# A change to a kernel

A Trainium2 kernel in raw Bass. Each change is traced through the code before it is run; then its result is given, and at the end why.

## The inputs

From the reference program:

~~~python
D_MODEL = 2048
BATCH = 1
SEQ = 256
DEPTH = 1
HG_HEADS = 16
HG_KDIM = 128
HG_VDIM = D_MODEL // HG_HEADS
HG_FDIM = HG_HEADS * HG_KDIM
HG_VWIDTH = HG_HEADS * HG_VDIM
HG_CHUNK = 64
MLA_HEADS = 16
Q_LORA = 512
KV_LORA = 512
QK_NOPE = 128
QK_ROPE = 64
V_DIM = 128
QK_DIM = QK_NOPE + QK_ROPE
ROPE_THETA = 10000.0
ATTN_BLOCK = 128
FF_MULT = 256
D_FF = ((8 * D_MODEL + 3 * FF_MULT - 1) // (3 * FF_MULT)) * FF_MULT
N_MOD = 6
EPS = 1e-6
IN_SIZES = (HG_FDIM, HG_FDIM, HG_VWIDTH, HG_VWIDTH,
            Q_LORA, KV_LORA, QK_ROPE,
            D_MODEL, D_MODEL)
IN_WIDTH = sum(IN_SIZES)
kernel_name = "hybrid_hgrn2_mla_swiglu_sandwich_adaln"
_drawn_inputs = setup_inputs
def setup_inputs(seed: int = 0) -> dict:
    key = jax.random.key(seed)
    ks = jax.random.split(key, 24)
    f32 = jnp.float32
    def nrm(k, shape, scale):
        return jax.random.normal(k, shape, f32) * scale
    def gain(k, shape):
        return 1.0 + 0.02 * jax.random.normal(k, shape, f32)
    L = DEPTH
    x = jax.random.normal(ks[0], (BATCH, SEQ, D_MODEL), f32)
    c = jax.random.normal(ks[1], (BATCH, D_MODEL), f32)
    offset = jax.random.randint(ks[2], (BATCH, 1), 0, 4096, dtype=jnp.int32)
    positions = (jnp.arange(SEQ, dtype=jnp.int32)[None, :] + offset).astype(jnp.int32)
    return {
        "x": x,
        "c": c,
        "positions": positions,
        "w_ada": nrm(ks[3], (L, D_MODEL, N_MOD * D_MODEL), 0.5 * D_MODEL ** -0.5),
        "b_ada": nrm(ks[4], (L, N_MOD * D_MODEL), 0.01),
        "g_pre_mix": gain(ks[5], (L, D_MODEL)),
        "w_in": nrm(ks[6], (L, D_MODEL, IN_WIDTH), D_MODEL ** -0.5),
        "lb_logits": nrm(ks[7], (DEPTH + 1, HG_FDIM), 0.1),
        "g_hg_out": gain(ks[8], (L, HG_VDIM)),
        "w_o_hg": nrm(ks[9], (L, HG_VWIDTH, D_MODEL), HG_VWIDTH ** -0.5),
        "g_q_lora": gain(ks[10], (L, Q_LORA)),
        "w_uq": nrm(ks[11], (L, Q_LORA, MLA_HEADS * QK_DIM), Q_LORA ** -0.5),
        "g_kv_lora": gain(ks[12], (L, KV_LORA)),
        "w_ukv": nrm(ks[13], (L, KV_LORA, MLA_HEADS * (QK_NOPE + V_DIM)), KV_LORA ** -0.5),
        "w_o_mla": nrm(ks[14], (L, MLA_HEADS * V_DIM, D_MODEL), (MLA_HEADS * V_DIM) ** -0.5),
        "w_out": nrm(ks[15], (L, D_MODEL, D_MODEL), D_MODEL ** -0.5),
        "g_post_mix": gain(ks[16], (L, D_MODEL)),
        "g_pre_ffn": gain(ks[17], (L, D_MODEL)),
        "w_gate_up": nrm(ks[18], (L, D_MODEL, 2 * D_FF), D_MODEL ** -0.5),
        "w_down": nrm(ks[19], (L, D_FF, D_MODEL), D_FF ** -0.5),
        "g_post_ffn": gain(ks[20], (L, D_MODEL)),
    }
def setup_inputs(seed=0):
    import zlib
    import numpy as np
    out = dict(_drawn_inputs(seed))
    spreads = {}
    factors = {'b_ada': 3.388,
     'g_pre_mix': 7.182,
     'lb_logits': 8.0,
     'g_hg_out': 8.0,
     'g_q_lora': 8.0,
     'g_kv_lora': 8.0,
     'g_post_mix': 8.0,
     'g_pre_ffn': 21.473,
     'g_post_ffn': 34.071}
    for name, (base, spread) in spreads.items():
        noise = np.random.default_rng([zlib.crc32(name.encode()), seed]).standard_normal(out[name].shape)
        drawn = base * np.exp(spread * noise) if base else spread * noise
        out[name] = __import__('jax').numpy.asarray(drawn.astype(out[name].dtype))
    for name, factor in factors.items():
        out[name] = (out[name] * factor).astype(out[name].dtype)
    return out
~~~

## The kernel

This version passes the check below. Parts that the changes do not touch are left out, as marked.

~~~python
from contextlib import ExitStack
import concourse.bass as bass
from concourse import mybir
F32 = mybir.dt.float32
F32R = mybir.dt.float32r
I32 = mybir.dt.int32
U8 = mybir.dt.uint8
ACT = mybir.ActivationFunctionType
ALU = mybir.AluOpType
AX = mybir.AxisListType
P = 128
TT = 2
T = TT * P
D = 2048
KD = D // P
NW = 512
KC = 2
GD = D // NW
CD = KD // KC
HPG = NW // P
# ... lines 21 to 25 left out
CR = NW // P // KC
# ... lines 27 to 31 left out
RING = 4
AHEAD = RING - 1
# ... lines 34 to 56 left out
class Place:
    def __init__(self, chunk, group, chunks=0, groups=0, i=0):
        self.chunk, self.group, self.chunks, self.groups, self.i = chunk, group, chunks, groups, i
    def slot(self, c):
        return (self.chunk + c) % RING
    def turn(self, c):
        return (self.chunk + c) // RING + self.i * (self.chunks // RING)
    def through(self, c):
        return self.i * self.chunks + (self.chunk + c + 1)
    def pair(self, g):
        return (self.group + g) % 2
    def starts(self, c):
        return self.chunks == 0 and self.chunk + c < RING
    def fresh(self, g):
        return self.groups == 0 and self.group + g < 2
    def freed(self, g):
        return self.i * (self.groups // 2) + (self.group + g) // 2
def build(nc, x, vectors, consts, masks, positions, ada0, ada1, ada2, ga_bias, post_rows, w_start, w_kr, w_uqn, w_uqr, w_uk, w_uv, w_hf,
          w_hq, w_hi, w_hg, w_omla, w_ohg, w_out, w_gate, w_up, w_down, out):
    ctx = ExitStack()
    with ctx:
        def sb(name, shape, dt=F32):
            return ctx.enter_context(nc.sbuf_tensor(name, shape, dt))
        raw = sb("raw", [P, RING, KC * NW])
        whi = sb("whi", [P, RING, KC * NW], F32R)
        wlo = sb("wlo", [P, RING, KC * NW], F32R)
        ada_raw = sb("ada_raw", [P, 2, KC * NW])
        ada_acc = sb("ada_acc", [P, ADA_W])
        hT_hi = sb("hT_hi", [P, KD, T], F32R)
        hT_lo = sb("hT_lo", [P, KD, T], F32R)
# ... lines 87 to 94 left out
        yb, ya = gate[:, 0], gate[:, 1]
        x2 = att[:]
        stage = sb("stage", [P, TT, NW])
        side = sb("side", [P, TT, NW])
# ... lines 99 to 101 left out
        dec = sb("dec", [P, 2, 2 * HPG * P])
# ... lines 103 to 119 left out
        stat = sb("stat", [P, 40])
        sums = sb("sums", [P, TT, GD])
        ident = con[:, K_ID:K_ID + P]
        ones = con[:, K_ONE:K_ONE + P]
        PS = ctx.enter_context(nc.psum_tensor("PS", [P, 8, NW], F32))
        XA, XB = 4, 6
# ... lines 126 to 129 left out
        post_gain = [mixed[:, i] for i in range(2)]
# ... lines 131 to 137 left out
        all_dec = dec[:].rearrange("p a b -> p (a b)")
# ... lines 139 to 159 left out
        def pairs(t, kp):
            return t[:, 2 * kp:2 * kp + 2, :].rearrange("p k t -> p (k t)")
# ... lines 162 to 168 left out
        def sig(name):
            if name not in sems:
                sems[name] = ctx.enter_context(nc.semaphore(name))
            return sems[name]
        raw_loaded = [sig(f"raw_loaded{s}") for s in range(RING)]
        ada_loaded = [sig(f"ada_loaded{s}") for s in range(ADA_SLOTS)]
        pair_free = [sig("pair_free0"), sig("pair_free1")]
        hi_ready, lo_ready, multiplied = sig("hi_ready"), sig("lo_ready"), sig("multiplied")
# ... lines 177 to 183 left out
        def freed_by(p, groups):
            return (groups - p + 1) // 2
# ... lines 186 to 196 left out
        N_ST = GD * CD
        B_OH, G_OH = B_OM + N_ST, G_OM + GD
        B_OUT, G_OUT = B_OH + N_ST, G_OH + GD
        B_FF, G_FF = B_OUT + N_ST, G_OUT + GD
# ... lines 201 to 213 left out
        E_UP, E_DOWN, E_LAST = CD, 2 * CD, F_N
# ... lines 215 to 228 left out
        KP = KD // 2
        HALF = KP // 2
        def row_bank(u):
            return (XB, XB + 1, 2 * place_tail.pair(I_HI), 2 * place_tail.pair(I_HI) + 1)[u] if u < HALF else XA + u % 2 if u < KP else XA + u % 4
        def row_home(u):
            stage_i, kp = divmod(u, KP)
            if stage_i == 0:
                return (rT_hi, rT_lo, kp) if kp < HALF else (hT_hi, hT_lo, kp)
            if stage_i == 1:
                return (hT_hi, hT_lo, kp) if kp < HALF else (rT_hi, rT_lo, kp - HALF)
            return (hT_hi, hT_lo, (kp + HALF) % KP)
        def row_freed(u):
            stage_i, kp = divmod(u, KP)
            if stage_i == 0:
                return place_lead.through(T_HF - 1) + (NG - 1) * T_N if kp < HALF else place_tail.through(T_UQ - 1)
# ... lines 244 to 249 stand in the diff
            sp.dma_start(vec[:], vectors).then_inc(sig("vectors_loaded"), 16)
            sp.dma_start(pos[:], positions).then_inc(sig("positions_loaded"), 16)
            sp.dma_start(con[:], consts).then_inc(sig("constants_loaded"), 16)
            def load_ada0(a):
                if a >= ADA_SLOTS:
                    sp.wait_ge(ada_step, a - ADA_SLOTS + 1)
                sp.dma_start(ada0_slot[a % ADA_SLOTS], ada0[a]).then_inc(ada_loaded[a % ADA_SLOTS], 16)
            sp.dma_start(yb, x).then_inc(sig("x_loaded"), 16)
            for a in range(KD):
                load_ada0(a)
            def load(pl, c, src, width=NW):
                if not pl.starts(c):
                    sp.wait_ge(lo_ready, pl.through(c) - RING)
                sp.dma_start(raw[:, pl.slot(c), 0:KC * width], src).then_inc(raw_loaded[pl.slot(c)], 16)
# ... lines 264 to 303 left out
            for pl, w, steps, first in ((place_om, w_omla, ADA_OM, S_OM), (place_oh, w_ohg, ADA_OH, S_OH)):
                for c in range(N_ST):
# ... lines 306 to 308 left out
                    if pl is place_oh and c == CD:
                        sp.wait_ge(sig("rows_transposed"), KP)
                        sp.dma_start(x2, x).then_inc(sig("x_again"), 16)
            for c in range(N_ST):
                load(place_out, c, w_out[c // CD, c % CD])
                if c == CD:
                    sp.wait_ge(sig("rows_transposed"), 3 * KP)
                    sp.dma_start(last_sum, ga_bias).then_inc(sig("bias_loaded"), 16)
                    sp.dma_start(post_gain[1], post_rows).then_inc(sig("rows_loaded"), 16)
            first = Place(B_FF, G_FF)
# ... lines 319 to 346 left out
            for tt in range(TT):
                for h in range(2):
                    sp.wait_ge(sig("x_final"), tt * GD + 2 * h + 2)
                    cols = slice(h * 2 * NW, (h + 1) * 2 * NW)
                    sp.dma_start(out[:, tt, cols], x2[:, tt, cols]).then_inc(sig("stored"), 16)
            sp.wait_ge(sig("stored"), 16 * TT * 2)
        @block.scalar
        def _(act):
            def high(pl, c, width=NW):
                act.wait_ge(raw_loaded[pl.slot(c)], (pl.turn(c) + 1) * 16)
                if not pl.starts(c):
                    act.wait_ge(multiplied, pl.through(c) - RING)
                w = KC * width
                nc.scalar.activation(whi[:, pl.slot(c), 0:w], raw[:, pl.slot(c), 0:w], ACT.Copy)\
                  .then_inc(hi_ready, 1)
            def from_pair(pl, g, c, dst, func=ACT.Copy, free=True, done=None):
                act.wait_ge(multiplied, pl.through(c))
                p = pl.pair(g)
                i = nc.scalar.activation(dst, banks(2 * p), func)
                i.then_inc(pair_free[p] if free else sig(done), 1)
            def square_sum(src, junk, to):
                return nc.scalar.activation(junk, src, ACT.Square, accum_out=to)
# ... lines 369 to 376 left out
            for tt in range(TT):
                if tt:
                    act.wait_ge(sig("x_squared"), tt)
                square_sum(yb[:, tt], gate[:, 1, tt], stat[:, tt:tt + 1]).then_inc(sig("x_squared"), 1)
# ... lines 381 to 384 left out
            for kp in range(KD // 2):
                act.wait_ge(sig("x_transposed"), kp + 1)
                nc.scalar.activation(xT[:, kp], PS[:, kp % 4, :], ACT.Copy).then_inc(sig("xT_copied"), 1)
            pl = place_c()
            def scale_quarter(n):
                act.wait_ge(sig("scale_h_ready"), n + 1)
                for kp in range(n * KP_Q, (n + 1) * KP_Q):
# ... lines 392 to 397 left out
                    nc.scalar.activation(pairs(hT_hi, kp), xT[:, kp], ACT.Copy).then_inc(sig("h_high"), 1)
            def summed(j):
                g = (PH - 1) * SG + j
                act.wait_ge(pair_free[pl.pair(g)], pl.freed(g) + 1)
# ... lines 402 to 440 left out
            nc.scalar.activation(krT[:].rearrange("p v t -> p (v t)"), PS[:, XA, :], ACT.Copy).then_inc(sig("krT_copied"), 1)
            gate_sigmoid(2 * GD - 1)
            def rows_high(u):
                hi, _, kp = row_home(u)
                act.wait_ge(sig("rows_transposed"), u + 1)
                act.wait_ge(multiplied, row_freed(u))
                gain = vec[:, C_GHG:C_GHG + 1] if u // KP == 1 else 1.0
                nc.scalar.activation(pairs(hi, kp), PS[:, row_bank(u), :], ACT.Copy, scale=gain).then_inc(sig("rows_high"), 1)
            def recur(pl, t, g):
# ... lines 450 to 455 left out
                if t == 4:
                    act.wait_ge(sig("hq_transposed"), g + 1)
                    nc.scalar.activation(qT[:], by_tile(XA), ACT.Sigmoid).then_inc(sig("q_sigmoid"), 1)
# ... lines 459 to 470 left out
                if t == DECAY[-1] + 1:
                    act.wait_ge(sig("cross_scored"), g + 1)
                    nc.scalar.activation(pTx, by_tile(XB)[:, HPG:], ACT.Copy).then_inc(sig("cross_copied"), 1)
                if t == T_UQ + 2:
                    from_pair(pl, I_HG, T_UQ - 1, side[:], ACT.Sigmoid, False, "og_sigmoid")
                if t == T_OSQ:
                    act.wait_ge(sig("o_summed"), g + 1)
                    nc.scalar.activation(dec[:, 0, :], flat_banks(XB), ACT.Square).then_inc(sig("o_squared"), 1)
            def attention(pl, t, g, back):
# ... lines 480 to 483 left out
                if t == 24:
                    act.wait_ge(sig("q_transposed"), g + 1)
                    nc.scalar.activation(qT[:], by_tile(XA), ACT.Copy).then_inc(sig("qT_copied"), 1)
# ... lines 487 to 489 left out
                if t == 27:
                    act.wait_ge(sig("k_transposed"), g + 1)
                    nc.scalar.activation(kT[:], by_tile(XB), ACT.Copy).then_inc(sig("kT_copied"), 1)
# ... lines 493 to 496 left out
                if t == 30:
                    act.wait_ge(sig("scored"), g + 1)
                    nc.scalar.activation(prob[:, :, 1, :], by_tile(XB)[:, 0:HPG], ACT.Copy).then_inc(sig("scores_copied"), 1)
                if t == 32:
                    act.wait_ge(sig("max_ready"), g + 1)
                    for h in range(HPG):
                        for tt in range(TT):
                            cols = prob[:, h, tt:1 + 2 * tt, :]
                            at = tt * HPG + h
                            nc.scalar.activation(cols, cols, ACT.Exp, bias=stat[:, 16 + at:17 + at], scale=SCALE,
                                                 accum_out=stat[:, 24 + at:25 + at]).then_inc(sig("exps"), 1)
                if t == 35:
                    act.wait_ge(sig("p_transposed"), g + 1)
                    nc.scalar.activation(pT[:], by_tile(XA), ACT.Copy).then_inc(sig("p_copied"), 1)
                    nc.scalar.activation(pTx, by_tile(XB)[:, 0:HPG], ACT.Copy).then_inc(sig("p_copied"), 1)
# ... lines 512 to 545 left out
            for c in range(N_ST):
                high(place_oh, c)
                for u in {15: (16, 17), 23: (18, 19), 31: (20, 21)}.get(c, ()):
                    rows_high(u)
            pl = place_out
            def copy_gain(which):
                act.wait_ge(sig("gain_spread"), which + 1)
                for i in range(2):
                    nc.scalar.activation(post_gain[which][:, i * 2 * NW:(i + 1) * 2 * NW], flat_banks(XA + 2 * i), ACT.Copy)\
                      .then_inc(sig("gain_copied"), 1)
            def square_out(j):
                act.wait_ge(multiplied, pl.through((j + 1) * CD - 1))
                for tt in range(TT):
                    if j or tt:
                        act.wait_ge(sig("y_squared"), j * TT + tt)
# ... lines 561 to 567 stand in the diff
                    rows_high(22)
                    rows_high(23)
                if i == 2 and j:
# ... lines 571 to 597 stand in the diff
            for c in range(CD, CD + 3):
                high(first, c)
            from_pair(first, 0, CD - 1, stage[:], ACT.Sigmoid, False, "ff_sigmoid")
            for c in range(CD + 3, 2 * CD):
                high(first, c)
            with act.Fori(1, NF - 1) as n:
                pl = place_ff(n)
                for c in range(7):
                    high(pl, c)
                hidden_high(n)
                for c in range(7, CD + 3):
                    high(pl, c)
                from_pair(pl, 0, CD - 1, stage[:], ACT.Sigmoid, False, "ff_sigmoid")
                for c in range(CD + 3, F_N):
                    high(pl, c)
            pl = place_end
            for c in range(E_LAST + GD * CR):
                high(pl, c)
# ... lines 616 to 624 left out
            for n in range(2):
                p = pl.pair(2 + GD + n)
                act.wait_ge(pair_free[p], pl.freed(2 + GD + n) + 1)
# ... lines 628 to 635 left out
        def _(pool):
            def power(src, width, name, count=0):
                pool.wait_ge(sig(name + "_mean"), count + 1)
                nc.gpsimd.tensor_tensor(src, src, con[:, K_POW:K_POW + width], ALU.pow)\
                  .then_inc(sig(name + "_rsqrt"), 1)
            pool.wait_ge(sig("constants_loaded"), 16)
            power(stat[:, 0:TT], TT, "trunk")
            for j in range(2):
                power(stat[:, 4 + 2 * j:6 + 2 * j], TT, "c", j)
            pool.wait_ge(sig("kr_multiplied"), 1)
            with pool.Fori(0, NG) as g:
                for L in range(len(LEVELS) + 1):
                    if L == 0:
                        pool.wait_ge(sig("b_ready"), g * 8 + 8)
                    if L >= 2:
# ... lines 651 to 663 stand in the diff
                p = pl.pair(g)
                for c in range(a, b):
                    if c == 0 and not pl.fresh(g):
                        pe.wait_ge(pair_free[p], pl.freed(g))
                    pe.wait_ge(lo_ready, pl.through(c0 + c))
                    s = pl.slot(c0 + c)
                    for tt in range(TT):
                        for k in range(KC):
                            kt = kt0 + c * KC + k
                            tok = slice(tt * P, (tt + 1) * P)
                            cols = slice(k * width, (k + 1) * width)
                            o = PS[:, 2 * p + tt, 0:width]
                            start, stop = c == 0 and k == 0, c == n - 1 and k == KC - 1
                            nc.tensor.matmul(o, hi[:, kt, tok], whi[:, s, cols], start=start, stop=False)
                            nc.tensor.matmul(o, hi[:, kt, tok], wlo[:, s, cols], start=False, stop=False)
                            last = nc.tensor.matmul(o, lo[:, kt, tok], whi[:, s, cols], start=False, stop=stop)
                    last.then_inc(multiplied, 1)
# ... lines 681 to 693 left out
            def attend():
                for h in range(HPG):
                    cols = slice(h * P, (h + 1) * P)
# ... lines 697 to 714 left out
            def sum_quarter(q):
                pe.wait_ge(ada_step, KD * (q + 1))
                sum_rows(quarter_sum[q % 2], XA, q * (ADA_W // P)).then_inc(sig("ada0_summed"), 1)
            def kr_multiply():
                pe.wait_ge(sig("kr_loaded"), 16)
                for tt in range(TT):
                    for k in range(KD):
                        o = PS[:, XB + tt, 0:ROPE]
                        at = (k % 2) * T + tt * P
# ... lines 724 to 728 left out
            for n in range(PH):
                for j in range(SG):
# ... lines 731 to 736 left out
                    if n == PH - 1:
                        if j == 3:
                            kr_multiply()
                        if j == 4:
                            pe.wait_ge(sig("c_normed"), TT)
                            transpose_group(stage, XA).then_inc(sig("c_transposed"), 1)
                        if j == 6:
                            pe.wait_ge(sig("kr_rotated"), 1)
                            pe.wait_ge(sig("c_normed"), 2 * TT)
                            transpose_group(side, XB).then_inc(sig("c_transposed"), 1)
# ... lines 747 to 777 left out
            def recur(pl, t, g):
                if t == 1:
                    pe.wait_ge(pair_free[pl.pair(-1)], pl.freed(-1) + 1)
                    pe.wait_ge(sig("mods_read"), g + 1)
                    transpose_group(side, XA).then_inc(sig("hq_transposed"), 1)
# ... lines 783 to 816 left out
            def attention(pl, t, g, back, total):
                if t == 21:
                    pe.wait_ge(sig("krT_copied"), 1)
                    pe.wait_ge(pair_free[pl.pair(I_UQ)], pl.freed(I_UQ) + 1)
                    transpose_group(stage, XA).then_inc(sig("q_transposed"), 1)
                if t == 24:
                    if back is not None:
                        pe.wait_ge(sig("o_normed"), back + 1)
                    pe.wait_ge(pair_free[pl.pair(I_UK)], pl.freed(I_UK) + 1)
# ... lines 826 to 862 left out
                if t == 38:
                    pe.wait_ge(sig("att_scaled"), g + 1)
                    pe.wait_ge(pair_free[pl.pair(I_HF)], pl.freed(I_HF) + 1)
# ... lines 866 to 875 left out
            for t in range(T_UQ):
# ... lines 877 to 881 left out
                if t == 11:
                    pe.wait_ge(pair_free[place_tail.pair(I_HI)], place_tail.freed(I_HI) + 1)
# ... lines 884 to 892 left out
            def stage_step(stage_i, pl, c):
                j, kp = divmod(c, CD)
                hi, lo, home = row_home(stage_i * KP + kp)
                if j == 0:
                    pe.wait_ge(sig("rows_low"), stage_i * KP + kp + 1)
# ... lines 898 to 910 left out
            for c in range(N_ST):
# ... lines 912 to 915 left out
                    transpose_rows(u)
                if c == 23:
                    pe.wait_ge(ada_step, ADA0 + 2 * S_OH + 2 * ADA_N)
                    for r, acc in enumerate(ada_sum):
                        last = sum_rows(acc, XA + 1, r * HPG)
                    last.then_inc(sig("ada_summed"), 1)
            def spread_gain(which):
                pe.wait_ge(sig("gain_diagonal"), which * KD)
                for k in range(KD):
                    last = nc.tensor.matmul(PS[:, XA + k // 4, (k % 4) * P:][:, 0:P], ones,
                                            diagonal(k),
# ... lines 927 to 945 stand in the diff
                        last = nc.tensor.matmul(PS[:, XA + kp % 4, (j * TT + tt) * P:][:, 0:P],
# ... lines 947 to 959 stand in the diff
                transpose_group(stage, XA).then_inc(sig("ff_transposed"), 1)
            def channel(n, with_gain):
                pl = place_ff(n)
                if with_gain:
                    pe.wait_ge(ada_step, ADA0 + 2 * S_FF + 4 * FF_ADA)
                    pe.wait_ge(sig("ff_low"), FF_ADA)
                    for j in range(GD):
                        last = nc.tensor.matmul(PS[:, XA + j, :], ones, last_sum[:, j * NW:(j + 1) * NW], start=True, stop=True)
                    last.then_inc(sig("gain_spread"), 1)
                multiply(pl, 0, CD, 0, 0, 4, hT_hi, hT_lo)
                if with_gain:
                    pe.wait_ge(sig("gain_rows"), 2)
                hidden_transposed(pl)
                multiply(pl, 0, CD, 0, 4, CD, hT_hi, hT_lo)
# ... lines 974 to 986 left out
            for j in range(GD):
                multiply(pl, 2 + j, CR, E_DOWN + j * CR, 0, CR, oT_hi, oT_lo)
                if j == 1:
                    pe.wait_ge(pair_free[pl.pair(1)], pl.freed(1) + 1)
                    transpose_group(stage, XA).then_inc(sig("ff_transposed"), 1)
# ... lines 992 to 994 left out
            for tt in range(TT):
                for j in range(2, GD):
                    p = pl.pair(2 + GD + j)
                    if tt == 0:
                        pe.wait_ge(pair_free[p], pl.freed(2 + GD + j))
                    for c in range(CR):
                        at = E_LAST + j * CR + c
                        pe.wait_ge(lo_ready, pl.through(at))
                        s = pl.slot(at)
                        for k in range(KC):
                            kt = c * KC + k
                            tok = slice(tt * P, (tt + 1) * P)
                            cols = slice(k * NW, (k + 1) * NW)
# ... lines 1008 to 1014 left out
        def _(dve):
            def low(pl, c, width=NW):
                dve.wait_ge(hi_ready, pl.through(c))
                w = KC * width
                s = pl.slot(c)
                nc.vector.tensor_tensor(wlo[:, s, 0:w], raw[:, s, 0:w], whi[:, s, 0:w].bitcast(F32), ALU.subtract)\
                  .then_inc(lo_ready, 1)
# ... lines 1022 to 1036 left out
            def piece(at, n, bank, count):
                dve.wait_ge(sig("ada_summed"), count + 1)
# ... lines 1039 to 1047 left out
            nc.vector.tensor_tensor(lb[:, 1], l0, lb[:, 0], ALU.subtract).then_inc(sig("lb_step"), 1)
            nc.vector.tensor_tensor(lb[:, 2], l1, lb[:, 0], ALU.subtract).then_inc(sig("lb_step"), 1)
# ... lines 1050 to 1061 left out
            nc.vector.tensor_scalar(turns, turns, -ROUND, None, ALU.add).then_inc(sig("angle_step"), 1)
# ... lines 1063 to 1068 left out
            def rsqrt_of(src, n, name, count=0, between=None):
                nc.vector.tensor_scalar(src, src, 1.0 / n, EPS, ALU.mult, ALU.add).then_inc(sig(name + "_mean"), 1)
                if between:
                    between()
                dve.wait_ge(sig(name + "_rsqrt"), count + 1)
            dve.wait_ge(sig("c_silu"), 1)
            def shift_and_scale(n):
                w = NW // P
                dve.wait_ge(sig("ada0_summed"), n + 1)
                nc.vector.tensor_tensor(
# ... lines 1079 to 1081 left out
                    ALU.add).then_inc(sig("mods0"), 1)
# ... lines 1083 to 1087 left out
            def quarter_low(n):
                for kp in range(n * KP_Q, (n + 1) * KP_Q):
# ... lines 1090 to 1092 left out
                    nc.vector.tensor_tensor(pairs(hT_lo, kp), xT[:, kp], pairs(hT_hi, kp).bitcast(F32),
                                            ALU.subtract).then_inc(sig("h_low"), 1)
# ... lines 1095 to 1102 left out
            def tables():
# ... lines 1104 to 1106 left out
                nc.vector.tensor_scalar(cos[:], cos[:], -2.0, 1.0, ALU.mult, ALU.add).then_inc(sig("cos_step"), 1)
                dve.wait_ge(sig("lb_exp"), 1)
                nc.vector.tensor_tensor(lb[:, 3], lb[:, 1], lb[:, 2], ALU.add).then_inc(sig("lb_step"), 1)
# ... lines 1110 to 1114 left out
                nc.vector.tensor_scalar(lb[:, 2], lb[:, 1], -1.0, 1.0, ALU.mult, ALU.add).then_inc(sig("lb_step"), 1)
# ... lines 1116 to 1197 left out
            def rows_low(u):
                hi, lo, kp = row_home(u)
                dve.wait_ge(sig("rows_high"), u + 1)
                rows, high = PS[:, row_bank(u), :], pairs(hi, kp).bitcast(F32)
# ... lines 1202 to 1207 left out
            def attention(pl, t, g, back, at):
# ... lines 1209 to 1215 left out
                if t == 30:
                    dve.wait_ge(sig("scored"), g + 1)
                    nc.vector.tensor_tensor(prob[:, :, 0:3:2, :], by_tile(XA).rearrange("p (h two) s -> p h two s", two=2),
                                            con[:, K_NEG:K_NEG + P].unsqueeze(1).unsqueeze(1).broadcast_to([P, HPG, 2, P]),
                                            ALU.add).then_inc(sig("scores_masked"), 1)
# ... lines 1221 to 1228 left out
                if t == 36:
                    dve.wait_ge(sig("exps"), g * 8 + 8)
                    nc.vector.reciprocal(stat[:, 24:32], stat[:, 24:32]).then_inc(sig("sums_inverted"), 1)
# ... lines 1232 to 1242 left out
            def recur(pl, t, g):
# ... lines 1244 to 1248 left out
                if t == 5:
                    dve.wait_ge(sig("q_sigmoid"), g + 1)
                    nc.vector.tensor_tensor(qT[:], qT[:], by_tile(XA), ALU.mult).then_inc(sig("q_ready"), 1)
# ... lines 1252 to 1285 left out
                if t == T_OG:
                    dve.wait_ge(sig("og_sigmoid"), g + 1)
                    p = pl.pair(I_HG)
                    nc.vector.tensor_tensor(side[:], side[:], banks(2 * p), ALU.mult).then_inc(pair_free[p], 1)
                if t == T_ON:
                    dve.wait_ge(sig("o_squared"), g + 1)
                    nc.vector.tensor_reduce(stat[:, 32:40], dec[:, 0].rearrange("p (i s) -> p i s", s=P), AX.X,
                                            ALU.add).then_inc(sig("o_square_sum"), 1)
# ... lines 1294 to 1299 left out
                    dve.wait_ge(pair_free[pl.pair(I_HG)], pl.freed(I_HG) + 1)
                    nc.vector.tensor_tensor(mixed[:, :, bass.ds(g * NW, NW)], dec[:, 1].rearrange("p (t c) -> p t c", t=TT),
                                            side[:], ALU.mult).then_inc(sig("o_gated"), 1)
# ... lines 1303 to 1326 left out
            def gated(pl, which, n):
                dve.wait_ge(sig("gate_ready"), 2 * GD)
                dve.wait_ge(multiplied, pl.through((n + 1) * CD - 1))
                p = pl.pair(n)
                cols = start_sum[2 + which * GD + n]
                nc.vector.tensor_tensor(cols, banks(2 * p), cols, ALU.mult).then_inc(pair_free[p], 1)
                if which:
                    dve.wait_ge(pair_free[p], pl.freed(n) + 1)
                    nc.vector.tensor_tensor(start_sum[2 + n], start_sum[2 + n], cols, ALU.add).then_inc(sig("merges"), 1)
# ... lines 1336 to 1364 left out
                dve.wait_ge(sig("gain_ready"), which)
                for k in range(KD):
                    nc.vector.tensor_scalar(diagonal(k), ident, gain_y[:, k:k + 1], None, ALU.mult)\
                      .then_inc(sig("gain_diagonal"), 1)
            pl = place_out
            def gain_pair(j):
                dve.wait_ge(multiplied, pl.through((j + 1) * CD - 1))
                p = pl.pair(j)
                dve.wait_ge(sig("gain_copied"), 2)
                dve.wait_ge(sig("y_squared"), (j + 1) * TT)
                nc.vector.tensor_tensor(ya[:, :, j * NW:(j + 1) * NW], banks(2 * p),
# ... lines 1376 to 1382 stand in the diff
                    rows_low(22)
                    rows_low(23)
                    make_gain(1, C_GPOST, GA_M)
                    nc.vector.scalar_tensor_tensor(out=scale_h[:], in0=mods[:, SC_F:SC_F + KD], scalar=1.0,
                                                   in1=vec[:, C_GPRE2:C_GPRE2 + KD], op0=ALU.add, op1=ALU.mult)\
# ... lines 1388 to 1422 stand in the diff
                nc.vector.tensor_tensor(stage[:], stage[:], banks(2 * p), ALU.mult).then_inc(pair_free[p], 1)
            def hidden_low(n, lo=oT_lo, hi=oT_hi):
                dve.wait_ge(sig("ff_high"), n)
                nc.vector.tensor_tensor(lo, by_ktile(XA), hi.bitcast(F32), ALU.subtract)\
                  .then_inc(sig("ff_low"), 1)
            def silu_gate(pl, n):
                dve.wait_ge(sig("ff_sigmoid"), n)
                p = pl.pair(0)
                nc.vector.tensor_tensor(stage[:], stage[:], banks(2 * p), ALU.mult).then_inc(pair_free[p], 1)
            for c in range(CD, 2 * CD):
                low(first, c)
                if c == CD + 3:
                    silu_gate(first, 1)
            def channel(n, with_ada, with_gain=False):
                pl = place_ff(n)
                for c in range(F_N):
                    low(pl, c)
                    if c == 3:
                        hidden(pl)
                    if c == 4 and with_gain:
                        dve.wait_ge(sig("gain_spread"), 2)
                        dve.wait_ge(sig("rows_loaded"), 16)
                        for j in range(2):
                            cols = post_gain[1][:, j * 2 * NW:(j + 1) * 2 * NW]
                            nc.vector.tensor_tensor(cols, cols, flat_banks(XA + 2 * j), ALU.mult).then_inc(sig("gain_rows"), 1)
# ... lines 1448 to 1457 left out
                    if with_ada and c in ADA_FF:
# ... lines 1459 to 1463 left out
                        nc.vector.scalar_tensor_tensor(out=acc, in0=ada_raw[:, q % 2],
                                                       scalar=csilu[:, bass.ds(n * 2 + (q // 2 - 2), 1)], in1=acc,
                                                       op0=ALU.mult, op1=ALU.add).then_inc(ada_step, 1)
# ... lines 1467 to 1470 left out
            def add_last(j):
                dve.wait_ge(multiplied, pl.through(E_LAST + j * CR + CR - 1))
                cols = slice(j * NW, (j + 1) * NW)
                p = pl.pair(2 + GD + j)
                nc.vector.tensor_tensor(ya[:, :, cols], ya[:, :, cols], banks(2 * p), ALU.add).then_inc(pair_free[p], 1)
                dve.wait_ge(pair_free[p], pl.freed(2 + GD + j) + 1)
            def add_rows(j, tt):
                cols = slice(j * NW, (j + 1) * NW)
# ... lines 1479 to 1481 left out
            def gain_last(j):
                cols = slice(j * NW, (j + 1) * NW)
                dve.wait_ge(sig("y2_squared"), (j + 1) * TT)
                dve.wait_ge(sig("gain_rows"), 2)
                nc.vector.tensor_tensor(ya[:, :, cols], ya[:, :, cols], post_gain[1][:, cols].unsqueeze(1)
                                        .broadcast_to([P, TT, NW]), ALU.mult).then_inc(sig("y2_gained"), 1)
            def gain_rows(j, tt):
                cols = slice(j * NW, (j + 1) * NW)
                nc.vector.tensor_tensor(ya[:, tt, cols], ya[:, tt, cols], post_gain[1][:, cols], ALU.mult)\
                  .then_inc(sig("y2_gained"), 1)
            for c in range(E_LAST + GD * CR):
# ... lines 1493 to 1502 left out
                if j in (0, 2, 4, 6):
                    j //= 2
                    add_pair(pl, 2 + j, E_DOWN + j * CR + CR - 1, ya[:, :, j * NW:(j + 1) * NW])
                if c == E_DOWN + 7:
                    hidden_low(NF, eT_lo, eT_hi)
                if c == E_LAST + 4:
                    add_last(0)
                if c == E_LAST + 6:
                    add_last(1)
            gain_last(0)
            gain_last(1)
            for tt in range(TT):
                for j in range(2, GD):
                    add_rows(j, tt)
# ... lines 1517 to 1524 stand in the diff
                    nc.vector.scalar_tensor_tensor(out=x2[:, tt, cols], in0=ya[:, tt, cols],
                                                   scalar=stat[:, 12 + tt:13 + tt], in1=x2[:, tt, cols],
                                                   op0=ALU.mult, op1=ALU.add).then_inc(sig("x_final"), 1)
def _by_columns(w, width=NW):
    k, n = w.shape
    return w.reshape(k // (KC * P), KC, P, n // width, width).transpose(3, 0, 2, 1, 4)\
            .reshape(n // width, k // (KC * P), P, KC * width)
def _by_rows(w):
    k, n = w.shape
    return w.reshape(k // NW, CR, KC, P, n // NW, NW).transpose(0, 4, 1, 3, 2, 5)\
            .reshape(k // NW, n // NW, CR, P, KC * NW)
def _columns(a):
    return a.reshape(-1, P).T
def kernel(x, c, positions, w_ada, b_ada, g_pre_mix, w_in, lb_logits, g_hg_out, w_o_hg, g_q_lora, w_uq,
# ... lines 1539 to 1566 left out
    at = 4 * D
# ... lines 1568 to 1599 left out
~~~

## The check

Each version is built for the chip and then run in the instruction-level simulator with its race detector on. The run must end, and the outputs must be finite and agree with the reference within bounds. A version can fail by a data race, a semaphore race, a deadlock, NaN or inf, wrong values, a read of memory that it has not written, or a refusal by the build. The simulator fills memory that was never written with NaN and refuses most reads of bytes that still belong to an earlier tile.

## Change 1, to the kernel above

~~~diff
--- before.py
+++ after.py
@@ -244,6 +244,15 @@
             if stage_i == 1:
                 return place_tail.through(T_UQ - 1) if kp < HALF else place_om.through(N_ST - CD + kp - HALF)
             return place_om.through(N_ST - 1) if kp < HALF else place_oh.through(N_ST - CD + kp - HALF)
+        H2 = [(kp, slice(tt * P, (tt + 1) * P)) for tt in range(TT) for kp in range(4)] + [(kp, slice(0, T)) for kp in range(4, KP)]
+        def h2_staged(u):
+            n = H2[u][1].stop - H2[u][1].start
+            return dec[:, u % 2, 0:2 * n]
+        def h2_part(t, u):
+            kp, tok = H2[u]
+            return t[:, 2 * kp:2 * kp + 2, tok]
+        def by_two(f):
+            return f.rearrange("p (k t) -> p k t", k=2)
         block = ctx.enter_context(nc.Block())
         @block.sync
         def _(sp):
@@ -561,7 +570,7 @@
                     nc.scalar.activation(dec[:, 0, 0:NW], PS[:, 2 * pl.pair(j) + tt, :], ACT.Square,
                                          accum_out=sums[:, tt, j:j + 1])\
                       .then_inc(sig("y_squared"), 1)
-            for c in range(GD * CD + AHEAD):
+            for c in range(GD * CD):
                 high(pl, c)
                 j, i = divmod(c, CD)
                 if c == 4:
@@ -571,27 +580,55 @@
                     square_out(j - 1)
                 if i == 3 and j == 1:
                     copy_gain(0)
-            for tt in range(TT):
-                act.wait_ge(sig("x_mixed"), tt + 1)
+            first = Place(B_FF, G_FF)
+            junk = side[:].rearrange("p t c -> p (t c)")
+            def square_out_rows(tt):
                 if tt:
-                    act.wait_ge(sig("x2_squared"), tt)
-                square_sum(x2[:, tt], all_dec, stat[:, 10 + tt:11 + tt]).then_inc(sig("x2_squared"), 1)
-            first = Place(B_FF, G_FF)
-            for kp in range(KD // 2):
-                if kp == 0 or kp > AHEAD:
-                    high(first, max(kp, AHEAD))
+                    act.wait_ge(multiplied, pl.through(N_ST - 1))
+                    act.wait_ge(sig("x2_squared"), 2)
+                else:
+                    act.wait_ge(sig("out_rows"), 1)
+                act.wait_ge(sig("y_squared"), (GD - 1) * TT + tt)
+                nc.scalar.activation(junk[:, 0:NW], PS[:, 2 * pl.pair(GD - 1) + tt, :], ACT.Square,
+                                     accum_out=sums[:, tt, GD - 1:GD]).then_inc(sig("y_squared"), 1)
+            def square_x2(tt, i):
+                act.wait_ge(sig("x_mixed"), 2 * tt + i + 1)
+                act.wait_ge(sig("y_squared"), (GD - 1) * TT + tt + 1)
+                if tt or i:
+                    act.wait_ge(sig("x2_squared"), 2 * tt + i)
+                square_sum(x2[:, tt, i * 2 * NW:(i + 1) * 2 * NW], junk, sums[:, tt, i:i + 1]).then_inc(sig("x2_squared"), 1)
+            def h2_high(u):
+                kp, tok = H2[u]
                 act.wait_ge(sig("scale_h_ready"), PH + 1)
-                act.wait_ge(sig("x2_transposed"), kp + 1)
-                if kp >= 2:
-                    act.wait_ge(sig("h2_low"), kp - 1)
+                act.wait_ge(sig("x2_transposed"), u + 1)
+                if u >= 2:
+                    act.wait_ge(sig("h2_low"), u - 1)
                 for j in range(2):
                     k = 2 * kp + j
-                    nc.scalar.activation(dec[:, kp % 2, j * T:(j + 1) * T], PS[:, XA + kp % 4, j * T:(j + 1) * T],
+                    nc.scalar.activation(by_two(h2_staged(u))[:, j], PS[:, XA + kp % 4, j * T + tok.start:j * T + tok.stop],
                                          ACT.Identity, scale=scale_h[:, k:k + 1], bias=mods[:, SH_F + k:SH_F + k + 1])\
                       .then_inc(sig("h2_scaled"), 1)
-                act.wait_ge(sig("h2_scaled"), 2 * kp + 2)
-                nc.scalar.activation(pairs(hT_hi, kp), dec[:, kp % 2, 0:NW], ACT.Copy)\
-                  .then_inc(sig("h2_high"), 1)
+                act.wait_ge(sig("h2_scaled"), 2 * u + 2)
+                nc.scalar.activation(h2_part(hT_hi, u), by_two(h2_staged(u)), ACT.Copy).then_inc(sig("h2_high"), 1)
+            square_out_rows(0)
+            high(first, 0)
+            high(first, 1)
+            square_x2(0, 0)
+            square_x2(0, 1)
+            square_out_rows(1)
+            high(first, 2)
+            h2_high(0)
+            h2_high(1)
+            square_x2(1, 0)
+            h2_high(2)
+            square_x2(1, 1)
+            h2_high(3)
+            high(first, 3)
+            for u in range(4, 8):
+                h2_high(u)
+            for u in range(8, len(H2)):
+                high(first, u - 4)
+                h2_high(u)
             def hidden_high(n, to=oT_hi):
                 act.wait_ge(sig("ff_transposed"), n)
                 nc.scalar.activation(to, by_ktile(XA), ACT.Copy).then_inc(sig("ff_high"), 1)
@@ -651,13 +688,13 @@
                         pool.wait_ge(sig("decayed"), g * 8 + (L - 1))
                     differences(nc.gpsimd, L).then_inc(sig("diffs"), 1)
                 power(stat[:, 32:40], TT * HPG, "o", g)
-            power(stat[:, 8:8 + TT], TT, "trunk", 1)
-            pool.wait_ge(sig("x_mixed"), TT)
-            power(stat[:, 10:10 + TT], TT, "trunk", 2)
-            pool.wait_ge(sig("h2_low"), KP)
+            for tt in range(TT):
+                power(stat[:, 8 + tt:9 + tt], 1, "trunk", 1 + 2 * tt)
+                power(stat[:, 10 + tt:11 + tt], 1, "trunk", 2 + 2 * tt)
+            pool.wait_ge(sig("h2_low"), len(H2))
             nc.gpsimd.memset(ya, 0.0).then_inc(sig("sums_zeroed"), 1)
             for tt in range(TT):
-                power(stat[:, 12 + tt:13 + tt], 1, "trunk", 3 + tt)
+                power(stat[:, 12 + tt:13 + tt], 1, "trunk", 5 + tt)
         @block.tensor
         def _(pe):
             def multiply(pl, g, n, c0, a, b, hi, lo, width=NW, kt0=0):
@@ -927,19 +964,44 @@
                                             start=True, stop=True)
                 last.then_inc(sig("gain_spread"), 1)
             pl = place_out
-            for c in range(N_ST):
+            def multiply_rows(pl, g, n, c0, c, tt, hi, lo, kt0=0):
+                p = pl.pair(g)
+                if c == 0 and tt == 0:
+                    pe.wait_ge(pair_free[p], pl.freed(g))
+                pe.wait_ge(lo_ready, pl.through(c0 + c))
+                s = pl.slot(c0 + c)
+                for k in range(KC):
+                    kt = kt0 + c * KC + k
+                    tok = slice(tt * P, (tt + 1) * P)
+                    cols = slice(k * NW, (k + 1) * NW)
+                    o = PS[:, 2 * p + tt, :]
+                    start, stop = c == 0 and k == 0, c == n - 1 and k == KC - 1
+                    nc.tensor.matmul(o, hi[:, kt, tok], whi[:, s, cols], start=start, stop=False)
+                    nc.tensor.matmul(o, hi[:, kt, tok], wlo[:, s, cols], start=False, stop=False)
+                    last = nc.tensor.matmul(o, lo[:, kt, tok], whi[:, s, cols], start=False, stop=stop)
+                return last
+            for c in range(N_ST - RING):
                 if c == CD:
                     spread_gain(1)
                 stage_step(2, pl, c)
                 if c == 1:
                     transpose_rows(22)
                     transpose_rows(23)
+            for tt in range(TT):
+                for kp in range(CD - RING, CD):
+                    hi, lo, home = row_home(2 * KP + kp)
+                    last = multiply_rows(pl, GD - 1, CD, (GD - 1) * CD, kp, tt, hi, lo, kt0=KC * (home - kp))
+                    if tt:
+                        last.then_inc(multiplied, 1)
+                if tt == 0:
+                    last.then_inc(sig("out_rows"), 1)
             pe.wait_ge(sig("gain_copied"), 2)
-            def transpose_x2(kp):
-                if kp >= 4:
-                    pe.wait_ge(sig("h2_scaled"), 2 * (kp - 3))
+            def transpose_x2(u):
+                kp, tok = H2[u]
+                if u >= 4:
+                    pe.wait_ge(sig("h2_scaled"), 2 * (u - 3))
                 for j in range(2):
-                    for tt in range(TT):
+                    for tt in range(tok.start // P, tok.stop // P):
                         if kp == 0 and j == 0:
                             pe.wait_ge(sig("rms_diagonal"), tt + 1)
                         k = 2 * kp + j
@@ -947,13 +1009,21 @@
                                                 x2[:, tt, k * P:(k + 1) * P], by_rms[:, tt], start=True, stop=True)
                 last.then_inc(sig("x2_transposed"), 1)
             first = Place(B_FF, G_FF)
-            for kp in range(4):
-                transpose_x2(kp)
-            for c in range(CD):
+            for u in range(4):
+                transpose_x2(u)
+            for c in range(4):
+                if c == 3:
+                    for u in range(4, 8):
+                        transpose_x2(u)
                 pe.wait_ge(sig("h2_low"), c + 1)
+                multiply_rows(first, 0, CD, 0, c, 0, hT_hi, hT_lo)
+            for c in range(4):
+                pe.wait_ge(sig("h2_low"), 4 + c + 1)
+                multiply_rows(first, 0, CD, 0, c, 1, hT_hi, hT_lo).then_inc(multiplied, 1)
+                transpose_x2(8 + c)
+            for c in range(4, CD):
+                pe.wait_ge(sig("h2_low"), 4 + c + 1)
                 multiply(first, 0, CD, 0, c, c + 1, hT_hi, hT_lo)
-                if c + 4 < KP:
-                    transpose_x2(c + 4)
             multiply(first, 1, CD, CD, 0, CD, hT_hi, hT_lo)
             def hidden_transposed(pl):
                 pe.wait_ge(pair_free[pl.pair(-1)], pl.freed(-1) + 1)
@@ -1376,7 +1446,7 @@
                                         post_gain[0][:, j * NW:(j + 1) * NW].unsqueeze(1)
                                         .broadcast_to([P, TT, NW]), ALU.mult)\
                   .then_inc(pair_free[p], 1)
-            for c in range(AHEAD, GD * CD + AHEAD):
+            for c in range(AHEAD, GD * CD):
                 low(pl, c)
                 j, i = divmod(c, CD)
                 if c == 5:
@@ -1388,35 +1458,64 @@
                       .then_inc(sig("scale_h_ready"), 1)
                 if i == 3 and j:
                     gain_pair(j - 1)
-            gain_pair(GD - 1)
-            def reciprocal_rms(at, count, between=None):
-                nc.vector.tensor_reduce(stat[:, at:at + TT], sums[:], AX.X, ALU.add)\
+            def gain_rows_out(tt):
+                if tt:
+                    dve.wait_ge(multiplied, pl.through(N_ST - 1))
+                else:
+                    dve.wait_ge(sig("out_rows"), 1)
+                cols = slice((GD - 1) * NW, GD * NW)
+                p = pl.pair(GD - 1)
+                nc.vector.tensor_tensor(ya[:, tt, cols], PS[:, 2 * p + tt, :], post_gain[0][:, cols], ALU.mult)\
+                  .then_inc(pair_free[p] if tt else sig("y_scaled"), 1)
+            def y_rms(tt):
+                dve.wait_ge(sig("y_squared"), (GD - 1) * TT + tt + 1)
+                nc.vector.tensor_reduce(stat[:, 8 + tt:9 + tt], sums[:, tt], AX.X, ALU.add).then_inc(sig("squares_summed"), 1)
+                dve.wait_ge(sig("squares_summed"), 2 * tt + 1)
+                rsqrt_of(stat[:, 8 + tt:9 + tt], D, "trunk", 1 + 2 * tt, lambda: gain_rows_out(tt))
+            def mix_x2(tt, i):
+                cols = slice(i * 2 * NW, (i + 1) * 2 * NW)
+                nc.vector.scalar_tensor_tensor(out=x2[:, tt, cols], in0=ya[:, tt, cols], scalar=stat[:, 8 + tt:9 + tt],
+                                               in1=x2[:, tt, cols], op0=ALU.mult, op1=ALU.add).then_inc(sig("x_mixed"), 1)
+            def x2_rms(tt, between=None):
+                dve.wait_ge(sig("x2_squared"), 2 * tt + 2)
+                nc.vector.tensor_reduce(stat[:, 10 + tt:11 + tt], sums[:, tt, 0:2], AX.X, ALU.add)\
                   .then_inc(sig("squares_summed"), 1)
-                dve.wait_ge(sig("squares_summed"), 1 if count == 1 else 2)
-                rsqrt_of(stat[:, at:at + TT], D, "trunk", count, between)
-            reciprocal_rms(8, 1)
-            dve.wait_ge(sig("x_again"), 16)
-            dve.wait_ge(pair_free[0], freed_by(0, G_FF))
-            dve.wait_ge(pair_free[1], freed_by(1, G_FF))
-            for tt in range(TT):
-                nc.vector.scalar_tensor_tensor(out=x2[:, tt], in0=ya[:, tt], scalar=stat[:, 8 + tt:9 + tt],
-                                               in1=x2[:, tt], op0=ALU.mult, op1=ALU.add)\
-                  .then_inc(sig("x_mixed"), 1)
-            dve.wait_ge(sig("x2_squared"), TT)
-            rsqrt_of(stat[:, 10:10 + TT], D, "trunk", 2)
-            for tt in range(TT):
+                dve.wait_ge(sig("squares_summed"), 2 * tt + 2)
+                rsqrt_of(stat[:, 10 + tt:11 + tt], D, "trunk", 2 + 2 * tt, between)
                 nc.vector.tensor_scalar(by_rms[:, tt], ident, stat[:, 10 + tt:11 + tt], None, ALU.mult)\
                   .then_inc(sig("rms_diagonal"), 1)
+            first = Place(B_FF, G_FF)
+            def h2_low(u):
+                dve.wait_ge(sig("h2_high"), u + 1)
+                nc.vector.tensor_tensor(h2_part(hT_lo, u), by_two(h2_staged(u)), h2_part(hT_hi, u).bitcast(F32), ALU.subtract)\
+                  .then_inc(sig("h2_low"), 1)
+            y_rms(0)
+            dve.wait_ge(sig("x_again"), 16)
+            dve.wait_ge(sig("y_scaled"), 1)
+            dve.wait_ge(pair_free[0], freed_by(0, G_FF))
+            dve.wait_ge(pair_free[1], freed_by(1, G_FF) - 1)
+            mix_x2(0, 0)
+            mix_x2(0, 1)
+            low(first, 0)
+            x2_rms(0)
+            y_rms(1)
+            dve.wait_ge(pair_free[1], freed_by(1, G_FF))
+            mix_x2(1, 0)
+            low(first, 1)
+            h2_low(0)
+            mix_x2(1, 1)
+            h2_low(1)
+            low(first, 2)
+            h2_low(2)
+            x2_rms(1)
+            h2_low(3)
+            low(first, 3)
             dve.wait_ge(sig("scale_h_ready"), PH + 1)
-            def h2_low(kp):
-                dve.wait_ge(sig("h2_high"), kp + 1)
-                nc.vector.tensor_tensor(pairs(hT_lo, kp), dec[:, kp % 2, 0:NW], pairs(hT_hi, kp).bitcast(F32),
-                                        ALU.subtract).then_inc(sig("h2_low"), 1)
-            first = Place(B_FF, G_FF)
-            for kp in range(KD // 2):
-                if kp == 0 or kp > AHEAD:
-                    low(first, max(kp, AHEAD))
-                h2_low(kp)
+            for u in range(4, 8):
+                h2_low(u)
+            for u in range(8, len(H2)):
+                low(first, u - 4)
+                h2_low(u)
             def hidden(pl, c=-1, g=-1):
                 dve.wait_ge(multiplied, pl.through(c))
                 p = pl.pair(g)
@@ -1517,8 +1616,8 @@
                 dve.wait_ge(sig("y2_squared"), 2 * TT + 2 * tt + 2)
                 nc.vector.tensor_reduce(stat[:, 12 + tt:13 + tt], sums[:, tt], AX.X, ALU.add)\
                   .then_inc(sig("squares_summed"), 1)
-                dve.wait_ge(sig("squares_summed"), 2 + tt)
-                rsqrt_of(stat[:, 12 + tt:13 + tt], D, "trunk", 3 + tt, lambda: [gain_rows(j, tt) for j in range(2, GD)])
+                dve.wait_ge(sig("squares_summed"), 5 + tt)
+                rsqrt_of(stat[:, 12 + tt:13 + tt], D, "trunk", 5 + tt, lambda: [gain_rows(j, tt) for j in range(2, GD)])
                 for n in range(GD):
                     cols = slice(n * NW, (n + 1) * NW)
                     dve.wait_ge(sig("y2_gained"), 2 * (tt + 1) + min(n - 1, 2) if n >= 2 else 2)
~~~

### Trace

1. The diff, hunk by hunk.
- `H2`: 12 units. u 0..3 are kp 0..3 for tt 0, u 4..7 the same kp for tt 1, u 8..11 are kp 4..7 over 256 tokens. Staging in `dec[:, u % 2]`.
- ScalarE loop loses `AHEAD`.
- ScalarE tail: `square_out_rows`, `square_x2` (into `side`, `sums`), `h2_high(u)`, banks `XA + kp % 4`.
- GpSimd: four one-column `power` calls, memset after `h2_low` 12, last counts 5 + tt.
- TensorE: `multiply_rows`, chunks 28..31 split by tt, new `out_rows`, `transpose_x2(u)`.
- TensorE: first FF group reordered.
- VectorE loop loses `AHEAD`.
- VectorE tail: `y_rms`, `mix_x2`, `x2_rms`, `h2_low(u)`, new `y_scaled`.
- Final counts become 5 + tt.

2. Counts. Constants: KD 16, GD 4, CD 8, KP 8, N_ST 32. `trunk` uses counts 0, then 1, 2, 3, 4 in VectorE order `y_rms(0)`, `x2_rms(0)`, `y_rms(1)`, `x2_rms(1)`, matching GpSimd's `1 + 2 * tt`, `2 + 2 * tt`, then 5 and 6. `squares_summed` reaches 1..4, then `5 + tt`. The old code counted 1 and then `2 + tt`, so the base is 0. `y_squared` goes 6, 7, 8; `x2_squared` 1..4; `multiplied` gains 28 + 4. The last group's `pair_free` gains one, at tt 1; the wait on `pair_free[1]` with `- 1` agrees with that group being pair 1. G_FF's definition chain starts in left-out lines.

3. Ring at the end of `place_out`. Does the tt 0 pass need a slot that only `multiplied` from the tt 1 pass frees? It needs `lo_ready` for chunks 28..31. `high(pl, 31)` waits `through(31) - 4 = through(27)`, raised in the ordinary loop. Four chunks fit four slots. `high(first, 0)` waits `through(28)`, raised in the tt 1 pass, which needs nothing further from ScalarE. No cycle here.

4. Ring in the first FF group. `multiply_rows(first, c, 0)` raises nothing for c 0..3. `high(first, 3)` waits `through_out(31)`. `high(first, 4)` waits `first.through(0)`, raised by tt 1, c 0, after `h2_low` 5. ScalarE runs `h2_high(4..7)` before `high(first, 4)`, so that is met.

5. Cross-engine cycle around `rms_diagonal` 2. `transpose_x2(4)` has kp 0 and waits for it. TensorE first needs `h2_low` 1, 2, 3 and `lo_ready` for first 0..2. VectorE issues `h2_low(0..2)` and `low(first, 0..2)` before `x2_rms(1)`, which needs `x2_squared` 4. ScalarE's `square_x2(1, 1)` needs `x_mixed` 4, issued after `h2_low(0)`, which needs only `h2_high(0)`. `h2_high(2)` needs `h2_low` 1 and `h2_high(3)` needs 2, both issued early enough. `y_rms(1)` needs `y_squared` 8, from `square_out_rows(1)`, which needs `x2_squared` 2. All resolve forward.

6. Banks XA..XA+3. `transpose_x2(u)` for u ≥ 4 waits `h2_scaled` `2 * (u - 3)`: u 4 (bank 4) waits 2, the reads of u 0; u 7 (bank 7) waits 8, u 3; u 8 (kp 4, bank 4) waits 10, u 4; u 11 waits 16, u 7. Each wait covers the previous reader of that bank. The columns written, `(j * TT + tt) * P`, equal `j * T + tok.start`. Every matmul is `start=True, stop=True`, so nothing accumulates.

7. Last output group, bank 2p for tt 0. ScalarE reads it after `out_rows`; VectorE's `gain_rows_out(0)` follows `y_squared` 7 in `y_rms`. The two readers are thus apart, as the Trainium skill's PSUM page requires even of two reads on one bank. TensorE meanwhile writes 2p + 1. For tt 1 the waits are `through(31)` and `y_squared` 8. The increments sit on the final matmul, and that page says matmuls complete in program order. `gain_copied` 2 was awaited in earlier `gain_pair` calls.

8. `sums` reuse. `square_x2(tt, i)` overwrites `sums[:, tt, i]`, read by `y_rms(tt)`'s reduce. VectorE waits `squares_summed` before `mix_x2`, and ScalarE waits `x_mixed`: closed. The later FFN squares come after `rms_diagonal` 2 by way of TensorE.

9. `junk` is `side` flattened, 1024 columns, matching `x2[:, tt, i * 1024:(i + 1) * 1024]`. Successive writes are chained: `y_squared` 7, `x2_squared` 1, 2, `y_squared` 8, `x2_squared` 3. A printed earlier user of `side`, the `o_gated` product, feeds `mixed`, which `post_gain` aliases; its consumers are left out. Most aliases at lines 126 to 159 are left out too.

10. `dec` staging. `h2_high(u)` waits `h2_low` u - 1, covering slot u % 2's reader u - 2. For u 0, `dec[:, 0]` last took `square_out`'s junk, and ScalarE has waited `y_squared` 7. Sizes are 256 or 512 of 1024 columns.

11. Overwriting `hT_hi` while the tt 1 pass still reads it. `row_home` for stage 2 gives `(kp + 4) % 8`, so chunks 28..31 (kp 4..7) read homes 0..3, k-tiles 0..7. `h2_high(0)` writes k-tiles 0, 1 at tokens 0..127; the tt 1 pass reads tokens 128..255. In any case ScalarE has already waited `multiplied` `through(31)` in `square_out_rows(1)`, before `h2_high(0)`. `h2_low(0)` follows `h2_high` 1. `kt0 = KC * (home - kp)` is -8, and `kt0 + c * KC + k` gives `2 * home + k`. The last line of `stage_step` is left out; the printed `rows_low` wait applies to j == 0 only. `start` stays false since c ≥ 4; `stop` falls at c 7.

12. First FF group accumulation. Each tt has its own bank and starts at c 0, k 0. tt 0, chunk c reads unit c, awaited by `h2_low` c + 1; tt 1 reads unit 4 + c; chunk c ≥ 4 reads unit c + 4, awaited by `4 + c + 1`. `pair_free` is taken at c 0, tt 0 and covers both banks. `h2_high(4)` writes tokens 128..255 while TensorE reads tokens 0..127: disjoint bytes.

13. `ya` and `x2`. `mix_x2(0, ·)` follows `y_scaled` and both `pair_free` waits; `mix_x2(1, ·)` follows the full `pair_free[1]`. `transpose_x2` reads `x2[:, tt]` after `rms_diagonal` tt + 1, raised after `x2_squared` 2tt + 2, which implies both mixes finished. The memset of `ya` waits `h2_low` 12, downstream of the same chain, so the removed `x_mixed` wait on GpSimd is covered.

14. Semaphore ordering. `pair_free[1]` is raised by ScalarE in FF groups only after TensorE waited on it. `y_scaled` and `out_rows` have one increment each. Two new semaphores and no new memory are added. Each new VectorE instruction has at most one PSUM input.

15. Weighing. No printed line yields a cycle, an unordered access or a miscount. The riskiest new access is ScalarE's write of `hT_hi` beside the split last group, closed by `act.wait_ge(multiplied, pl.through(N_ST - 1))` in `square_out_rows(1)`. Residual doubt lies in the left-out aliases of `side` and `by_rms`. The forecast is a pass.

Verdict before the run: it passes the check (chance of passing: 82 in 100).

### Result

The version passed the check. It also gave the right result on a Trainium2 chip.

## Why change 1 passed

A near version failed with a data race:

~~~text
PsumBankConflict: PSUM bank conflict (core 0): PE WRITE(PS) and the earlier Activation READ(PS) both use PSUM bank 7, partitions 0-31, and nothing orders them: the earlier instruction is Activation instruction #621 and engine PE is only synchronized with Activation instructions through #619.
Prior Instruction I-2969 : ACT Activation out=[dt.float32@dec_set+1152:[[2048, 128], [1, 128]]] in=[dt.float32@PS_set+3840:[[4096, 128], [1, 128]], dt.float32@mods_set+55:[[96, 128], [1, 1]], dt.float32@scale_h_set+7:[[16, 128], [1, 1]], 0] func=ActivationFunctionType.Identity  update:S[h2_scaled]++1
[cut]
~~~

From that version to this one:

~~~diff
--- before.py
+++ after.py
@@ -999,6 +999,6 @@
             def transpose_x2(u):
                 kp, tok = H2[u]
-                if kp >= 4:
-                    pe.wait_ge(sig("h2_scaled"), 2 * (kp + 1))
+                if u >= 4:
+                    pe.wait_ge(sig("h2_scaled"), 2 * (u - 3))
                 for j in range(2):
                     for tt in range(tok.start // P, tok.stop // P):
~~~

The fragile place is the reuse of PSUM banks `XA + kp % 4` by `transpose_x2`. The change splits kp 0..3 by tt, so units u 4..7 return to banks 4..7 with kp still below 4. The line that keeps it right is `if u >= 4: pe.wait_ge(sig("h2_scaled"), 2 * (u - 3))`: unit u waits until both ScalarE reads of unit u - 4 have completed.

The near version tested `kp >= 4`, so u 4..7 had no such wait; for u 8..11 both forms give 10, 12, 14, 16. Before u 4, TensorE has waited for `h2_low` 3 and `rms_diagonal` 2, which cover `h2_high(0..2)` but not `h2_high(3)`. The message matches: I-2969 reads `PS_set+3840` = 7·512 + 256, so bank 7, j 1, tt 0, with `scale_h_set+7`, k 7, kp 3: the second read of u 3. The write's line is cut from the message, but `transpose_x2(7)` is the only write to bank 7 between `transpose_x2(3)` and TensorE's wait for `h2_low` 4, which covers that read. In the passing version it waits for `h2_scaled` 8.

The columns are disjoint (256..383 read; 128..255 and 384..511 written). The deciding rule comes from the Trainium skill's PSUM page and the message agrees: two engines on one bank × quadrant collide even at different addresses. The near version on a chip: not run. In the old kernel, each kp was transposed once, so `kp >= 4` marked every reuse.

The trace in hindsight. Step 6 decided it: u 7 on bank 7 waits for `h2_scaled` 8, exactly the pair that the near version left unordered. Its counts 2, 8, 10, 16 hold.

Steps 2 (parity of G_FF), 9 (aliases of `side`) and 11 (last line of `stage_step`) rested on left-out lines. Step 14 spoke of ScalarE raising `pair_free[1]` in FF groups, which the printed lines do not show. Step 15 named the `hT_hi` write as riskiest; the near version points to bank reuse instead. The pass under the race detector settles the alias doubts on `side` and `by_rms` for the simulator, and the chip run gave right values.

To carry over. When a loop that cycles over PSUM banks is split into more units, re-key the bank-reuse wait to the unit index, and list for each write the last reader of that bank, even where the columns differ.
